# One hybrid layer step: SSD, forgetting attention, gated feed-forward, norms

A Trainium2 kernel in Tile, and a series of changes to it. Each change is traced through the code, then its result is given.

The kernel processes 2048 prompt tokens in four parts of 512, together with one tile of 8 × 16 sample tokens. For each part `a_head` normalises the inputs into split high/low windows, and `a_body` multiplies them with weights that pass through the 2-slot tag `craw` and the 3-slot tag `cmw`. Attention scores and weighted sums, the SSD chunks and the sample attention are generators that one loop interleaves by step counts, exchanging data through DRAM tiles such as `mix_d`. An output projection and the feed-forward parts follow. Tile derives every semaphore from the data dependencies, while `manual_schedule` holds the tensor, Vector, Scalar and GpSimd instructions of its block in code order.

## The inputs

The reference program's inputs, by name, type and shape:

~~~text
x_prompt: float32 [1, 2048, 1024]
x_sample: float32 [8, 16, 1024]
cache_fox_k: float32 [1, 8, 512, 8, 64]
cache_fox_v: float32 [1, 8, 512, 8, 64]
cache_fox_logf: float32 [1, 8, 512, 8]
state_ssd: float32 [1, 8, 8, 64, 128]
state_ssd_conv: float32 [1, 8, 3, 1024]
state_ffn_conv: float32 [1, 8, 2, 5632]
norm1_g: float32 [1, 1024]
w_in: float32 [1, 1024, 3088]
ssd_conv_w: float32 [1, 4, 1024]
ssd_conv_b: float32 [1, 1024]
ssd_dt_bias: float32 [1, 8]
ssd_a_log: float32 [1, 8]
ssd_d: float32 [1, 8]
ssd_norm_g: float32 [1, 512]
fox_f_bias: float32 [1, 8]
w_out: float32 [1, 1024, 1024]
norm2_g: float32 [1, 1024]
w_up: float32 [1, 1024, 5632]
ffn_conv_w: float32 [1, 3, 5632]
ffn_conv_b: float32 [1, 5632]
w_down: float32 [1, 2816, 1024]
final_norm_g: float32 [1024]
~~~

## The kernel

This version passes the check below. Parts that the changes do not touch are left out, as marked.

~~~python
from contextlib import ExitStack
import concourse.bass as bass
import concourse.tile as tile
from concourse import mybir
from concourse.masks import make_identity
from concourse._compat import with_exitstack
F32 = mybir.dt.float32
F32R = mybir.dt.float32r
BF16 = mybir.dt.bfloat16
AF = mybir.ActivationFunctionType
ALU = mybir.AluOpType
AX = mybir.AxisListType
PSUM = bass.MemoryType.PSUM
DRAM = bass.MemoryType.DRAM
P = 128
D = 1024
KT = D // P
SEQ = 2048
NB = 8
NT = 16
PAST = 512
TOK = SEQ + NB * NT
NTILE = TOK // P
SMP = NTILE - 1
H = 8
HD = 64
FF = 2816
NFF = FF // P
EPS = 1e-6
NEG = -1.0e30
C_Z, C_X, C_DT, C_Q, C_K, C_V, C_F = 0, 512, 1536, 1544, 2056, 2568, 3080
PAD1 = 4
PAD2 = 2
NPART = 4
FPARTS = [
# ... lines 36 to 39 left out
GRP = 2
KB = 4
DQ = "sass"
YB = 9
WB = 6
XB = 1
QB = 4
PB = 5
WA = 3
LEAD = 4
def win_width(w, pad):
    return pad + (w[1] - w[0]) + (P if w[2] else 0)
def win_tiles(w):
    return [c for c in range(w[0] // P, w[1] // P)] + ([SMP] if w[2] else [])
@with_exitstack
def hybrid_step(ctx: ExitStack, tc: tile.TileContext, i: dict, o: dict):
    nc = tc.nc
    V, S, G, T = nc.vector, nc.scalar, nc.gpsimd, nc.tensor
    dma, dW, dS, dA = ({"s": nc.sync, "a": nc.scalar, "g": nc.gpsimd}[x].dma_start for x in DQ)
    ctx.enter_context(nc.allow_non_contiguous_dma(reason="small layout moves"))
    dram = ctx.enter_context(tc.tile_pool(name="dram", bufs=1, space=DRAM))
    q1_d = dram.tile([H, 2, HD, SEQ], F32, name="q1_d")
    q2_d = dram.tile([H, 68, SEQ], F32, name="q2_d")
    k1_d = dram.tile([H, 2, HD, SEQ], F32, name="k1_d")
    k2_d = dram.tile([H, 68, SEQ], F32, name="k2_d")
    qs_d = dram.tile([4, P, P], F32, name="qs_d")
    z_d = dram.tile([NTILE, P, 512], F32, name="z_d")
    xb_d = dram.tile([NTILE, P, 8, P], F32, name="xb_d")
    mix_d = dram.tile([NTILE, P, KT, P], F32, name="mix_d")
    h_d = dram.tile([NTILE, P, D], F32, name="h_d")
    ac_d = dram.tile([NTILE, H, P], F32, name="ac_d")
    sf_d = dram.tile([2, NB, H, PAST], F32, name="sf_d")
    kT_d = o["p_fox_kT"]
    const = ctx.enter_context(tc.tile_pool(name="const", bufs=1))
    ident = const.tile([P, P], F32, name="ident")
    make_identity(nc, ident)
    mhalf = const.tile([P, 4], F32, name="mhalf")
    V.memset(mhalf, -0.5)
    B = ExitStack()
    cb = B.enter_context(tc.tile_pool(name="cb", bufs=1, side="right"))
    ones = cb.tile([P, P], F32, name="ones")
    V.memset(ones, 1.0)
    g1c = cb.tile([P, KT], F32, name="g1c")
    nc.scalar.dma_start(g1c, i["g1c"])
    def split(src, hi, lo, heng, leng):
        if heng is S:
            S.copy(hi, src)
        else:
            heng.tensor_copy(hi, src)
        leng.tensor_sub(lo, src, hi.bitcast(F32))
    def split2(src, hi, lo, leng):
        S.copy(hi, src)
        m = src.shape[1] // 2
        for c in (slice(0, m), slice(m, 2 * m)):
            leng.tensor_sub(lo[:, c], src[:, c], hi[:, c].bitcast(F32))
    def rsq(ss, n):
        G.tensor_scalar(ss, ss, 1.0 / n, EPS, op0=ALU.mult, op1=ALU.add)
        G.tensor_tensor(ss, ss, mhalf[:, 0:ss.shape[1]], op=ALU.pow)
    def mm3(ps, whi, wlo, wt, W, n):
        for k in range(n):
            T.matmul(ps[:, :W], whi(k), wt[:, 0, k, :W], start=k == 0, stop=False)
            T.matmul(ps[:, :W], whi(k), wt[:, 1, k, :W], start=False, stop=False)
            T.matmul(ps[:, :W], wlo(k), wt[:, 0, k, :W], start=False, stop=k == n - 1)
    def h3(ap):
        return ap.rearrange("p (h d) -> p h d", h=8)
    def b8(ap):
        return ap.unsqueeze(2).to_broadcast([P, 8, 64])
    A = ExitStack()
    bp = B.enter_context(tc.tile_pool(name="b", bufs=1, side="right"))
    psb = B.enter_context(tc.tile_pool(name="psb", bufs=1, space=PSUM, side="right"))
    ap_ = A.enter_context(tc.tile_pool(name="a", bufs=1, reuse_waits="tile"))
    psa = A.enter_context(tc.tile_pool(name="psa", bufs=1, space=PSUM, reuse_waits="tile"))
    def at(shape, tag, bufs, dt=F32):
        return ap_.tile(shape, dt, tag=tag, name=tag, bufs=bufs)
    def mmt():
        return psa.tile([P, 512], F32, tag="mm", name="mm", bufs=3)
    def tpt():
        return psa.tile([P, 512], F32, tag="mm", name="tp", bufs=3)
    def bt_(shape, tag, bufs, dt=F32):
        return bp.tile(shape, dt, tag=tag, name=tag, bufs=bufs)
    def pss():
        return psb.tile([P, 512], F32, tag="s", name="s", bufs=4)
    wins_of = {}
    def part_windows(p):
        t0 = p * 512
        return [(t0, t0 + 256, False), (t0 + 256, t0 + 512, p == 0)]
    def a_head(p):
        first = p == 0
        prev = wins_of[p - 1][-1] if p else None
        wins_of[p] = []
        todo = []
        for e, w in enumerate(part_windows(p)):
            todo.append((e, w, w[0] // P, 2, PAD1, i["xTw"][w[0] // 256]))
            if w[2]:
                todo.append((e, w, SMP, 1, PAD1 + w[1] - w[0], i["xTs"]))
        def load(e, w, c0, n, col, xsrc):
            xTs = []
            for kk in range(0, KT, 4):
                xT = at([P, 4, 256], "qk" if first and e and n == 2 else "xT", 2)
                dma(xT[:, :, :n * P], xsrc[:, kk:kk + 4])
                xTs.append(xT)
            return xTs
        def sizes_by_columns(n, xTs):
            sq = []
            for kk in range(2):
                sq.append(bt_([P, 4 * 264], "k12", KB)[:, 0:D].rearrange("p (k t) -> p k t", k=4))
                S.activation(sq[kk][:, :, :n * P], xTs[kk][:, :, :n * P], AF.Square)
            pz = tpt()
            for c in range(n):
                for k in range(KT):
                    T.matmul(pz[:, c:c + 1], sq[k // 4][:, k % 4, c * P:(c + 1) * P], ones[:, 0:1], start=k == 0, stop=k == KT - 1)
            ss = at([P, 2], "ss", 4)
            V.tensor_scalar(ss[:, 0:n], pz[:, 0:n], 1.0 / D, EPS, op0=ALU.mult, op1=ALU.add)
            G.tensor_tensor(ss[:, 0:n], ss[:, 0:n], mhalf[:, 0:n], op=ALU.pow)
            return [ss[:, c:c + 1] for c in range(n)]
        def half_row(n):
            xt = at([P, 512], "xt", XB)
            dma(xt, i["xr"][todo[0][2] + n // 2][:, n % 2 * 512:(n % 2 + 1) * 512])
            return xt
        def diagonals(ss):
            dgs = []
            for x in ss:
                dg = at([P, P], "dg", 2)
                if first:
                    V.tensor_scalar_mul(dg, ident, x)
                else:
                    S.activation(dg, ident, AF.Identity, scale=x)
                dgs.append(dg)
            return dgs
        def rows(e, w, c0, n, col, xsrc, xTs, dgs):
            N = n * P
            if col == PAD1:
                W = win_width(w, PAD1)
                wt = at([P, 2, KT, W], f"nT{e}", 1, F32R)
                if not e and first:
                    V.memset(wt[:, :, :, 0:PAD1].bitcast(F32), 0.0)
                else:
                    pw, pt = wins_of[p][0] if e else prev
                    ed = PAD1 + pw[1] - pw[0]
                    V.tensor_copy(wt[:, :, :, 0:PAD1], pt[:, :, :, ed - PAD1:ed].bitcast(F32))
                wins_of[p].append((w, wt))
            wt = wins_of[p][e][1]
            pr = tpt()
            for c in range(n):
                T.matmul(pr[:, c * P:(c + 1) * P], ones, dgs[c], start=True, stop=True)
            for kk in range(0, KT, 4):
                xT = xTs[kk // 4]
                for k in range(4):
                    V.scalar_tensor_tensor(xT[:, k, :N], xT[:, k, :N], g1c[:, kk + k:kk + k + 1], pr[:, :N],
                                           op0=ALU.mult, op1=ALU.mult)
                split(xT[:, :, :N], wt[:, 0, kk:kk + 4, col:col + N], wt[:, 1, kk:kk + 4, col:col + N], S,
                      V if kk or first else G)
                if not kk:
                    yield
        if first:
            for t in todo:
                xTs = load(*t)
                if t is todo[0]:
                    wload()
                    wload()
                ss = sizes_by_columns(t[3], xTs)
                if t is todo[0]:
                    wsplit()
                dgs = diagonals(ss)
                yield
                for _ in rows(*t, xTs, dgs):
                    pass
                if t is todo[0]:
                    wsplit()
                yield
            return
        xTs = load(*todo[0])
        xt = half_row(0)
        yield
        ss = []
        for n in range(8):
            if n % 2 == 0:
                x = at([P, 2], "ss", 4)
            S.activation(xt, xt, AF.Square, accum_out=x[:, n % 2:n % 2 + 1])
            if n < 7:
                xt = half_row(n + 1)
            if n % 2:
                V.tensor_add(x[:, 0:1], x[:, 0:1], x[:, 1:2])
                rsq(x[:, 0:1], D)
                ss.append(x[:, 0:1])
            yield
        dgs = diagonals(ss[0:2])
        yield
        yield from rows(*todo[0], xTs, dgs)
        xTs = load(*todo[1])
        dgs = diagonals(ss[2:4])
        yield
        yield from rows(*todo[1], xTs, dgs)
        yield
    def gates(p, dtf):
        n = 5 if p == 0 else 4
        cs = [SMP] if p == 0 else []
        t = at([P, 5, 16], "g_t", 1)
        u = at([P, 5, 16], "g_u", 1)
# ... lines 239 to 264 left out
        if p == 0:
            dS(o["logf"][:, SMP], lf[:, 4])
        yield
        yield
        pc = tpt()
        T.matmul(pc[:, 0:64], tri, ld[:, 0:4].rearrange("p c x -> p (c x)"), start=True, stop=True)
        T.matmul(pc[:, 128:192], ones, ld[:, 0:4].rearrange("p c x -> p (c x)"), start=True, stop=True)
        if p == 0:
            T.matmul(pc[:, 64:80], btri, ld[:, 4], start=True, stop=True)
# ... lines 274 to 277 left out
        V.tensor_sub(tp_, ct[:, 1, :, 0:8], ct[:, 0, :, 0:8])
        regs = [(slice(0, 4), slice(4 * p, 4 * p + 4))] + ([(slice(4, 5), slice(SMP, SMP + 1))] if p == 0 else [])
        for a, b in regs:
            V.tensor_copy(dt_t[:, b], t[:, a, 0:8])
# ... lines 282 to 294 left out
        if p == 0:
            dS(ac_d[SMP], ar[32:40])
        nf = at([P, 4, 8], "g_nf", 1)
        for c in range(4):
# ... lines 299 to 315 left out
        pd = tpt()
        T.matmul(pd[:, 0:64], ones, dm.rearrange("p b h -> p (b h)"), start=True, stop=True)
        S.activation(decs.rearrange("p b h -> p (b h)"), pd[:, 0:64], AF.Exp)
        clf = at([P, 512], "xT", 2)
        dma(clf[:, 0:256], i["clf"])
        pc = tpt()
        T.matmul(pc[:, 0:256], tri, clf[:, 0:256], start=True, stop=True)
        T.matmul(pc[:, 256:512], ones, clf[:, 0:256], start=True, stop=True)
        lcs = pc[:, 0:256].rearrange("p (b c h) -> p b c h", c=4, h=8)
        ltt = pc[:, 256:512].rearrange("p (b c h) -> p b c h", c=4, h=8)
# ... lines 326 to 353 left out
    def queue_of_weights():
        q = []
        for p in range(NPART):
            for x in ("v1", 0, "v0", 4, 1, 5, 2, 6, 3, 7, 8, "z0", 9, "z1", 10, 11, 12, 13, 14, 15):
                if isinstance(x, int):
                    q.append((i["w_cm"][x], None))
                else:
                    src, n = {"v1": (i["w_tm0"], 272), "v0": (i["w_tm"][0], 256), "z0": (i["w_tm"][1], 256),
                              "z1": (i["w_tm"][2], 256)}[x]
                    q += [(src[:, 4 * e:4 * e + 4], n) for e in range(2)]
        return q
    wq, raws, tiles, used = queue_of_weights(), [], [], [0]
    def wload():
        src, n = wq[len(raws)]
        raw = at([P, 4 * 272], "craw", 2)
        raw = raw[:, 0:D].rearrange("p (k c) -> p k c", c=P) if n is None else raw[:, 0:4 * n].rearrange("p (k c) -> p k c", c=n)
        dma(raw, src.rearrange("p (k c) -> p k c", c=P) if n is None else src)
        raws.append(raw)
    def wsplit():
        j = len(tiles)
        n = wq[j][1]
        if n is None:
            we = at([P, 2, KT, P], "cmw", WA, F32R)
        else:
            we = at([P, 2, 4, n], "cmw", WA, F32R)
        split2(raws[j], we[:, 0], we[:, 1], G)
        tiles.append(we)
    def pump():
        if len(tiles) < len(raws) and len(tiles) - used[0] < WA:
            wsplit()
        while len(raws) < len(wq) and len(raws) - len(tiles) < 2:
            wload()
    def need(n):
        while len(tiles) < used[0] + n:
            if len(raws) == len(tiles):
                wload()
            wsplit()
        return tiles[used[0]:used[0] + n]
    def a_body(p):
        wins = wins_of[p]
        def proj_tm(n, use):
            wm = need(2)
            for w, wt in wins:
                for c in win_tiles(w):
                    ps = mmt()
                    a = PAD1 + (c * P if c != SMP else w[1]) - w[0]
                    for k in range(KT):
                        we = wm[k // 4][:, :, k % 4]
# ... lines 402 to 410 left out
        def use_v(half):
            def f(ps, c):
                vt = at([P, 256], "ev", 3)
                S.copy(vt, ps[:, 0:256])
                dS(o["v"][c][:, half * 256:(half + 1) * 256], vt)
                if half == 1:
                    V.tensor_copy(dtf[:, 4 if c == SMP else c % 4], ps[:, 256:272])
            return f
        def use_z(half):
            def f(ps, c):
                th = at([P, 256], "ev", 3)
                S.activation(th, ps[:, 0:256], AF.Tanh, scale=0.5)
                zt = at([P, 256], "ev", 3)
                V.scalar_tensor_tensor(zt, th, 1.0, ps[:, 0:256], op0=ALU.add, op1=ALU.mult)
                dS(z_d[c][:, half * 256:(half + 1) * 256], zt)
            return f
        def proj_cm(use, pad):
            wc, = need(1)
            for w, wt in wins:
                W = win_width(w, PAD1) - PAD1 + pad
# ... lines 431 to 468 left out
        def use_x(ct):
            def f(ps, w, W):
# ... lines 471 to 488 left out
                if w[2]:
                    dS(xb_d[SMP, :, ct, :], th[:, 256:384])
                    V.tensor_copy(cs1[:, ct, 3:27], ps[:, W - 24:W])
                if w[1] == SEQ:
# ... lines 493 to 496 left out
        def rest():
            yield from proj_cm(use_qk(0, 0), 0)
            yield from proj_tm(256, use_v(0))
            yield from proj_cm(use_qk(1, 0), 0)
            for pair in range(1, 4):
                yield from proj_cm(use_qk(0, pair), 0)
                yield from proj_cm(use_qk(1, pair), 0)
# ... lines 504 to 615 left out
    def load_k(h, kb):
        k12 = bt_([P, 2, 528], "k12", KB, F32R)
        cc = slice(kb * 512, (kb + 1) * 512)
        dma(k12[:, 0, 0:512].bitcast(F32), k1_d[h].rearrange("a d k -> (a d) k")[:, cc])
        dma(k12[0:68, 1, 0:512].bitcast(F32), k2_d[h, :, cc])
        return k12
    def load_ks(h, kb):
        ks = bt_([P, 512], "ks", 3, F32R)
        dma(ks[0:68].bitcast(F32), k2_d[h, :, kb * 512:(kb + 1) * 512])
        return ks
    def load_v(h, kb):
        vr = bt_([P, 4, P], "v", 3)
        e = h % 2 * HD
        G.memset(vr[:, :, HD - e:2 * HD - e], 1.0)
        dma(vr[:, :, e:e + HD], o["v"][4 * kb:4 * kb + 4, :, h * HD:(h + 1) * HD].rearrange("c p d -> p c d"))
        return vr
    def load_q(h, qb):
        q12 = bt_([P, 2, 512], "q12", QB, F32R)
        cc = slice(qb * 512, (qb + 1) * 512)
        dma(q12[:, 0].bitcast(F32), q1_d[h].rearrange("a d k -> (a d) k")[:, cc])
        dma(q12[0:68, 1].bitcast(F32), q2_d[h, :, cc])
        return q12
    mhs = [cb.tile([P, 4, 68], F32R, name=f"mh{e}") for e in range(2)]
# ... lines 639 to 641 left out
    def s_phase(h, qb, done, rest):
# ... lines 643 to 645 left out
        for kb in range(qb + 1):
            ks = load_ks(h, kb)
            for qi in range(4):
# ... lines 649 to 651 left out
                W = (qi + 1) * P if kb == qb else 512
# ... lines 653 to 660 left out
        if nb > 1:
            M = bt_([P, 4], "M", 2)
            V.tensor_reduce(M, nm[:, :, :nb], op=ALU.min, axis=AX.X)
        else:
            M = nm[:, :, 0]
        mh = mhs[h % 2]
        split(M, mh[:, :, 66], mh[:, :, 67], V, V)
        def shift():
            pt = pss()
            for c in range(4):
                T.transpose(pt[0:68, c * P:(c + 1) * P], mh[:, c].bitcast(F32), ident)
            V.tensor_copy(q12[64:68, 1], pt[64:68])
            done.append(q12)
# ... lines 674 to 676 left out
    def weigh(pv, vr, jj, of, pr, first, last, end):
        m = T.matmul(pv[:, of:512], vr[:, jj], pr[:, :512 - of], start=first, stop=last)
        pv_ins.append(m.ins)
        if last:
            end()
    def t_phase(h, qb, q12, yl, dn):
        pv = []
        order = [qb] + list(range(qb))
        def end():
            e = h % 2
            rs, ot = slice(e * 64, e * 64 + 64), slice(64 - e * 64, 128 - e * 64)
            S.copy(yl[rs], pv[0][rs])
            S.copy(dn[rs], pv[0][ot])
            if e:
                for a in range(4):
                    chores.append(lambda cc=slice(a * P, (a + 1) * P): V.reciprocal(dn[:, cc], dn[:, cc]))
                chores.append(norm)
        def norm():
            V.tensor_mul(yl, yl, dn)
            dS(mix_d[4 * qb:4 * qb + 4, :, 4 + h // 2, :].rearrange("c p t -> p c t"), yl.rearrange("p (c t) -> p c t", t=P))
        for kb in order:
            kk = load_k(h, kb)
            vr = load_v(h, kb)
            for jj in range(4):
                of = jj * P if kb == qb else 0
                W = 512 - of
# ... lines 703 to 711 left out
                while len(late) >= (3 if late and late[0][0] == "first" else 2):
                    kind, a, x = late.pop(0)
                    if kind == "first":
                        a.append(psb.tile([P, 512], F32, tag="pv", name="pv", bufs=1))
# ... lines 716 to 718 left out
    def t_rest():
        while late:
            kind, a, x = late.pop(0)
            weigh(a[0], *x)
        while chores:
            chores.pop(0)()
    def attention():
        done, rest = [], []
        heads = [(p, h) for p in range(NPART) for h in range(H)]
        size = [4 * (p + 1) for p, h in heads]
        def scores():
            for p, h in heads:
                yield from s_phase(h, p, done, rest)
            rest.pop()()
        ahead = scores()
        at_s, cum = 0, 0
        for n, (p, h) in enumerate(heads):
            if h % 2 == 0:
                yl = bt_([P, 512], "yl", 2)
                dn = bt_([P, 512], "rdb", 2)
            if n == 0:
                for _ in range(size[0] + LEAD):
                    next(ahead, None)
                    at_s += 1
                    yield None
            k = 0
            nxt = size[n + 1] if n + 1 < len(heads) else 0
            for _ in t_phase(h, p, done[n], yl, dn):
                k += 1
                if chores:
                    chores.pop(0)()
                while at_s < cum + size[n] + nxt * k // size[n] + LEAD:
                    next(ahead, None)
                    at_s += 1
                yield p
            cum += size[n]
            while len(done) <= n + 1 < len(heads):
                next(ahead, None)
        t_rest()
    def sample_attention():
# ... lines 759 to 773 left out
        HW = (PAST + NT) // 2
# ... lines 775 to 787 left out
        for b in range(NB):
# ... lines 789 to 792 left out
            for a in range(2):
                kt = bt_([P, 2, PAST + NT], "k12", KB)
                dma(kt[:, :, 0:PAST], i["ckT"][b, 2 * a:2 * a + 2].rearrange("j p k -> p j k"))
                V.tensor_copy(kt[:, :, PAST:], kTs.rearrange("p j (t b) -> p j b t", b=NB)[:, 2 * a:2 * a + 2, b])
                kT += [kt[:, 0], kt[:, 1]]
            vn = bt_([NT, 512], "yl", 2)
            dma(vn, o["v"][SMP].rearrange("(t b) d -> b t d", b=NB)[b])
            for a in range(2):
                vt = bt_([P, 2, 528], "k12", KB)
                dma(vt[:, :, 0:512], i["cv"][b, a * 256:(a + 1) * 256].rearrange("(c p) d -> p c d", p=P))
                vc += [vt[:, 0], vt[:, 1]]
# ... lines 804 to 833 left out
            yield
            pz = pss()
            for c in range(5):
                for j in range(4):
                    js = slice(j * P, (j + 1) * P)
                    T.matmul(pz[32 * j:32 * j + 32, 0:P], pT[:, c * P + 32 * j:c * P + 32 * j + 32] if c < 4 else pt5[:, 32 * j:32 * j + 32],
                             vc[c][:, js] if c < 4 else vn[:, js], start=c == 0, stop=c == 4, tile_position=(0, 32 * j))
            zs = bt_([P, 64], "zs", 2)
            V.tensor_scalar_mul(zs, pz[:, 0:64], nm[:, 6:7])
            V.scalar_tensor_tensor(zs, pz[:, 64:128], nm[:, 7:8], zs, op0=ALU.mult, op1=ALU.add)
            yield
            pk = pss()
# ... lines 846 to 848 left out
        for h in range(H):
            dS(mix_d[SMP, (h % 2) * 64:(h % 2 + 1) * 64, 4 + h // 2, :], ys[:, h])
    tp = op = pso = None
    wo, ready = [], []
    def out_weights():
        raws = {}
        def load(k):
            raws[k] = op.tile([P, D], F32, tag="raw", name="raw", bufs=2)
            dma(raws[k], i["w_out"][0, k * P:(k + 1) * P, :])
        load(0)
        load(1)
        yield ("wait", 3)
        for k in range(KT):
            w = op.tile([P, 2, D], F32R, tag="wo", name="wo", bufs=KT)
            split(raws[k], w[:, 0], w[:, 1], G, G)
            wo.append(w)
            if k + 2 < KT:
                load(k + 2)
            yield ("wait", 2)
    def out_rows(c):
        mr = op.tile([P, KT, P], F32, tag="raw", name="raw", bufs=2)
        parts = [slice(0, KT - 1), slice(KT - 1, KT)] if 12 <= c < 16 else [slice(0, KT)]
        for ks in parts:
            dA(mr[:, ks], mix_d[c][:, ks])
        yield
        mx = op.tile([P, 2, KT, P], F32R, tag="mx", name="mx", bufs=2)
        for ks in parts:
            split(mr[:, ks], mx[:, 0, ks], mx[:, 1, ks], S, V)
        yield mx
    def out_proj(c, after=None, mx=None, nxt=None):
        if mx is None:
            g = out_rows(c)
            next(g)
            mx = next(g)
        y = op.tile([P, D], F32, tag="y", name="y", bufs=1)
        dA(y, i["xr"][c])
        ps = [pso.tile([P, 512], F32, tag="dn", name="dn") for _ in range(2)]
        def part(e, k):
            cc = slice(e * 512, (e + 1) * 512)
            T.matmul(ps[e], mx[:, 0, k], wo[k][:, 0, cc], start=k == 0, stop=False)
            T.matmul(ps[e], mx[:, 0, k], wo[k][:, 1, cc], start=False, stop=False)
            T.matmul(ps[e], mx[:, 1, k], wo[k][:, 0, cc], start=False, stop=k == KT - 1)
        with tc.issue_after(after) if after is not None else ExitStack():
            if c >= 12 and c != SMP:
                for k in range(KT):
                    for e in range(2):
                        part(e, k)
            else:
                for e in range(2):
                    for k in range(KT):
                        part(e, k)
                        if k % 2:
                            yield 1.36
                        if e and k == 4 and nxt is not None:
                            ready.append(next(nxt))
        for e in range(2):
            cc = slice(e * 512, (e + 1) * 512)
            V.tensor_add(y[:, cc], y[:, cc], ps[e])
        dS(h_d[c], y)
    ys_ = {}
    nwin = []
    def prep(w, early=False):
        W = win_width(w, PAD2)
        wt = nTp.tile([P, 2, KT, W], F32R, tag="nT", name="nT")
# ... lines 913 to 919 left out
        for c in win_tiles(w):
            col = PAD2 + c * P - w[0] if c != SMP else sb
            nt = tp.tile([P, D], F32, tag="nt", name="nt")
            ss = tp.tile([P, 2], F32, tag="ss", name="ss")
            if early:
                dA(nt, h_d[c])
                for e in range(2):
                    jk = tp.tile([P, 512], F32, tag="ac0", name="ac")
                    S.activation(jk, nt[:, e * 512:(e + 1) * 512], AF.Square, accum_out=ss[:, e:e + 1])
                V.tensor_add(ss[:, 0:1], ss[:, 0:1], ss[:, 1:2])
                src = nt
            else:
                src = yp.tile([P, D], F32, tag="y", name="y")
                dA(src, h_d[c])
                ys_[c] = src
                S.activation(nt, src, AF.Square, accum_out=ss[:, 0:1])
            rsq(ss[:, 0:1], D)
            V.scalar_tensor_tensor(nt, src, ss[:, 0:1], g2B, op0=ALU.mult, op1=ALU.mult)
            for kk in range(2):
                ptt = psm.tile([P, 4, P], F32, tag="mm", name="tp")
                for k in range(4):
                    T.transpose(ptt[:, k, :], nt[:, (4 * kk + k) * P:(4 * kk + k + 1) * P], ident)
                split(ptt, wt[:, 0, 4 * kk:4 * kk + 4, col:col + P], wt[:, 1, 4 * kk:4 * kk + 4, col:col + P], S, V)
        nwin.append((w, wt))
    def load_w(src):
        raw = rp.tile([P, D], F32, tag="raw", name="raw")
        dW(raw, src)
        wr = bp3.tile([P, 2, D], F32R, tag="w", name="wr", bufs=WB)
        split(raw, wr[:, 0], wr[:, 1], S, G)
        return wr
    def up(f, wg, ht, base, w, wt):
        W = win_width(w, PAD2)
# ... lines 952 to 954 left out
        for e in range(2):
            ct = f + e * NFF
            ps = psm.tile([P, 512], F32, tag="mm", name="mm")
            wc = wg[e].rearrange("p a (k c) -> p a k c", c=P)
            mm3(ps, lambda k: wc[:, 0, k, :], lambda k: wc[:, 1, k, :], wt, W, KT)
            ac = tp.tile([P, 512], F32, tag=f"ac{e}", name="ac")
            S.activation(ac[:, :off], ps[:, PAD2:W], AF.Identity, scale=cw2[:, ct, 2:3], bias=cw2[:, ct, 3:4])
            for j in range(2):
                V.scalar_tensor_tensor(ac[:, 0:n], ps[:, j:j + n], cw2[:, ct, j:j + 1], ac[:, 0:n], op0=ALU.mult, op1=ALU.add)
            if w[2]:
# ... lines 965 to 970 left out
                V.tensor_copy(cs2[:, ct, 2:18], ps[:, W - 16:W])
            acc.append(ac)
        silu = S.activation(acc[0][:, :off], acc[0][:, :off], AF.Silu)
        V.tensor_mul(acc[0][:, :off], acc[0][:, :off], acc[1][:, :off])
        split(acc[0][:, :off], ht[:, 0, base:base + off], ht[:, 1, base:base + off], V, V)
        return silu.ins
    def down(g, tiles):
        for n, c in enumerate(tiles):
            for e in range(2):
                cc = slice(e * 512, (e + 1) * 512)
                ps = psd.tile([P, 512], F32, tag="dn", name="dn")
                ts_ = slice(n * P, (n + 1) * P)
                for x, (ht, wd) in enumerate(g):
                    T.matmul(ps, ht[:, 0, ts_], wd[:, 0, cc], start=x == 0, stop=False)
                    T.matmul(ps, ht[:, 0, ts_], wd[:, 1, cc], start=False, stop=False)
                    T.matmul(ps, ht[:, 1, ts_], wd[:, 0, cc], start=False, stop=x == len(g) - 1)
                V.tensor_add(ys_[c][:, cc], ys_[c][:, cc], ps)
    def finish(c):
        y = ys_.pop(c)
        nt = tp.tile([P, D], F32, tag="nt", name="nt")
        ss = tp.tile([P, 2], F32, tag="ss", name="ss")
        S.activation(nt, y, AF.Square, accum_out=ss[:, 0:1])
        rsq(ss[:, 0:1], D)
        for e in range(2):
            cc = slice(e * 512, (e + 1) * 512)
            V.scalar_tensor_tensor(y[:, cc], y[:, cc], ss[:, 0:1], gfB[:, cc], op0=ALU.mult, op1=ALU.mult)
            dS(o["y"][c][:, cc], y[:, cc])
    def ffn_part(x):
        part = FPARTS[x]
        tiles = [c for w in part for c in win_tiles(w)]
        wins = [nwin[-2], nwin[-1]] if x == 0 else [nwin[-1]]
        last = x == len(FPARTS) - 1
        for f0 in range(0, NFF, GRP):
            fs = range(f0, f0 + GRP)
            hts, wgs = {}, {}
            def begin(f):
                hts[f] = bp3.tile([P, 2, len(tiles) * P], F32R, tag="ht", name="ht", bufs=4)
                wgs[f] = [load_w(i["w_up"][f + e * NFF]) for e in range(2)]
            def one_up(f, k):
                return up(f, wgs[f], hts[f], k * len(win_tiles(part[0])) * P, *wins[k])
            if f0 == 0 or f0 + GRP >= NFF:
                for f in fs:
                    begin(f)
                    ins = one_up(f, 0)
                if f0 == 0 and x == 0:
                    with tc.issue_after(ins):
                        for c in tiles:
                            ys_[c] = yp.tile([P, D], F32, tag="y", name="y")
                            dA(ys_[c], h_d[c])
                if f0 == 0 and x > 0:
                    prep(part[1])
                    wins.append(nwin[-1])
                for f in fs:
                    one_up(f, 1)
# ... lines 1025 to 1037 left out
    head0 = a_head(0)
    next(head0)
    next(head0)
    tri = cb.tile([P, P], F32, name="tri")
    G.affine_select(tri, ones, pattern=[[1, P]], compare_op=ALU.is_ge, fill=0.0, base=0, channel_multiplier=-1)
    blkb = cb.tile([P, NB], F32, name="blkb")
    V.tensor_reduce(blkb, ident.rearrange("p (t b) -> p b t", b=NB), op=ALU.add, axis=AX.X)
    blk2 = cb.tile([P, NT, NB], F32, name="blk2")
    V.tensor_copy(blk2, blkb[:, None, :].to_broadcast([P, NT, NB]))
    blk2 = blk2.rearrange("p t b -> p (t b)")
    btri = cb.tile([P, P], F32, name="btri")
    G.affine_select(btri, blk2, pattern=[[1, P]], compare_op=ALU.is_ge, fill=0.0, base=0, channel_multiplier=-1)
    o3 = ones.rearrange("p (b t) -> p b t", t=NT)
    bh3 = cb.tile([P, 8, NT], F32, name="bh3")
    G.affine_select(bh3, o3, pattern=[[-NT, 8], [0, NT]], compare_op=ALU.is_ge, fill=0.0, base=0, channel_multiplier=1)
    G.affine_select(bh3, bh3, pattern=[[NT, 8], [0, NT]], compare_op=ALU.is_ge, fill=0.0, base=NT - 1, channel_multiplier=-1)
    identb = cb.tile([P, P], BF16, name="identb")
    V.tensor_copy(identb, ident)
    maskT = cb.tile([P, P], BF16, name="maskT")
    V.memset(maskT, 0.0)
    G.affine_select(maskT, maskT, pattern=[[-1, P]], compare_op=ALU.is_ge, fill=NEG, base=0, channel_multiplier=1)
    cw1 = cb.tile([P, 8, 5], F32, name="cw1")
    dma(cw1, i["cw1"])
    V.tensor_scalar_mul(cw1, cw1, 0.5)
    b16 = cb.tile([P, 16], F32, name="b16")
    dma(b16[:, 0:8], i["ssd_dt_bias"][0:1, :].to_broadcast([P, 8]))
    dma(b16[:, 8:16], i["fox_f_bias"][0:1, :].to_broadcast([P, 8]))
    abc = cb.tile([P, 8], F32, name="abc")
# ... lines 1066 to 1068 left out
    dbc = cb.tile([P, 8], F32, name="dbc")
    dma(dbc, i["ssd_d"][0:1, :].to_broadcast([P, 8]))
    ngB = cb.tile([P, 512], F32, name="ngB")
    dma(ngB, i["ssd_norm_g"][0:1, :].to_broadcast([P, 512]))
    cs1 = cb.tile([P, 8, 27], F32, name="cs1")
    dt_t = cb.tile([P, NTILE, 8], F32, name="dt_t")
    acs = cb.tile([P, NTILE, 8], F32, name="acs")
    te = cb.tile([P, NTILE, 8], F32, name="te")
    ea = cb.tile([P, NTILE, 8], F32, name="ea")
    dec = cb.tile([P, 16, 8], F32, name="dec")
    decs = cb.tile([P, NB, 8], F32, name="decs")
    car = cb.tile([P, 8], F32, name="car")
    V.memset(car, 0.0)
    nfs = cb.tile([8, 2, P], F32, name="nfs")
    sst = cb.tile([P, 512], F32, name="sst")
    V.memset(sst, 0.0)
    sc1 = cb.tile([P, 8, 3, NB], F32, name="sc1")
# ... lines 1086 to 1096 left out
    def constant_rows():
        cst = bt_([2, 2, 512], "q12", QB)
        V.memset(cst[:, 0], 1.0)
        V.memset(cst[:, 1], 0.0)
        for row, v in ((q2_d[:, 64:66], 0), (q2_d[:, 66:68], 1), (k2_d[:, 66:68], 0)):
            for c in range(4):
                dma(row.rearrange("h r k -> r h k")[:, :, c * 512:(c + 1) * 512], cst[:, v:v + 1].to_broadcast([2, H, 512]))
    def chain(*gs):
        for g in gs:
            yield from g
    def chunks(*cs):
        return chain(*(ssd_chunk(c) for c in cs))
    def part_steps(p):
        body = bodies[p]
        hd = a_head(p + 1) if p + 1 < NPART else None
        for k, c in enumerate(body):
            if c is None:
                break
            if hd and (k >= 8 and k % 2 == 0 and k <= 24 or k == 40):
                next(hd)
            yield c
        if not hd:
            return
        next(hd)
        yield ("wait", 1)
        next(hd)
        yield ("wait", 3)
        next(hd)
        yield ("wait", 1)
        next(hd)
        bodies.append(a_body(p + 1))
        for c in bodies[p + 1]:
            if c is None:
                return
            yield c
    def out_steps():
        A.close()
        open_out()
        yield from out_weights()
        cs = [SMP] + list(range(11))
        g = out_rows(cs[0])
        next(g)
        yield ("wait", 3)
        mx = next(g)
        for n, c in enumerate(cs):
            g = out_rows(cs[n + 1]) if n + 1 < len(cs) else None
            if g:
                next(g)
            yield from out_proj(c, None, mx, g)
            mx = ready.pop() if g else None
    F = ExitStack()
    O = ExitStack()
    def open_out():
        nonlocal tp, op, pso
        tp = F.enter_context(tc.tile_pool(name="t3", bufs=2, reuse_waits="tile"))
        op = O.enter_context(tc.tile_pool(name="op", bufs=1, reuse_waits="tile"))
        pso = O.enter_context(tc.tile_pool(name="pso", bufs=3, space=PSUM, reuse_waits="tile"))
    fill = [(0, 157.0, 20), (1, 140.0, 80), (2, 140.0, 172), (3, 69.0, 216), (4, 132.0, 318)]
    sides = {0: (sample_attention, 6 * NB + 1), 1: (lambda: chunks(SMP, 0, 1), 45), 2: (lambda: chunks(2, 3, 4, 5, 6), 61),
             3: (lambda: chunks(*range(7, 16)), 109)}
    with tc.manual_schedule(engines={e.engine for e in (T, V, S, G)}):
        bodies = [a_body(0)]
        for k, c in enumerate(bodies[0]):
            if c is None:
                break
            if k < 4:
                next(head0)
            pump()
            if k == 12:
                constant_rows()
        att = attention()
        n = hold = 0
        stage, credit = 0, 0.0
        gen = part_steps(0)
        side, given, total, cnt, side_p = None, 0, 0, 0, -1
        for u in att:
            if u is None:
                credit += 3.0
            else:
                if u != side_p:
                    for _ in side or ():
                        pass
                    side_p = u
                    f, total = sides[u]
                    side, given, cnt = f(), 0, 0
                n += 1
                cnt += 1
                while given < total * cnt // (32 * (u + 1)):
                    next(side, None)
                    given += 1
                if hold:
                    hold -= 1
                    continue
                if gen is not None:
                    start = fill[stage - 1][2] if stage else 0
                    credit += fill[stage][1] / (fill[stage][2] - start)
            while gen is not None and credit > 0 and not hold:
                c = next(gen, None)
                if stage < 4:
                    pump()
                if c is None:
                    stage += 1
                    gen = (part_steps(stage) if stage < NPART else out_steps()) if stage < len(fill) else None
                elif isinstance(c, tuple):
                    hold = c[1]
                else:
                    credit -= c
        for _ in side:
            pass
        if gen is not None:
            for _ in gen:
                pass
    B.close()
    one = F.enter_context(tc.tile_pool(name="o3", bufs=1, side="right", reuse_waits="tile"))
    g2B = one.tile([P, D], F32, name="g2B")
    dA(g2B, i["norm2_g"][0:1, :].to_broadcast([P, D]))
    yp = F.enter_context(tc.tile_pool(name="y3", bufs=YB, side="right", reuse_waits="tile"))
    nTp = F.enter_context(tc.tile_pool(name="nT2", bufs=2, side="right", reuse_waits="tile"))
    psm = F.enter_context(tc.tile_pool(name="psm3", bufs=5, space=PSUM, side="right", reuse_waits="tile"))
    for w, cs in zip(FPARTS[0], ((11, 12, 13), (14, 15))):
        prep(w, True)
        for c in cs:
            for _ in out_proj(c, None if c >= 12 else pv_ins[-1]):
                pass
    gfB = one.tile([P, D], F32, name="gfB")
    dA(gfB, i["final_norm_g"].rearrange("(a d) -> a d", a=1).to_broadcast([P, D]))
    cw2 = one.tile([P, 2 * NFF, 4], F32, name="cw2")
    dA(cw2, i["cw2"])
    s2 = tp.tile([P, 2 * NFF, 2, NB], F32, tag="nt", name="s2")
    dA(s2, i["st2"])
    sc2 = one.tile([P, 2 * NFF, 2, NB], F32, name="sc2")
    tm2 = tp.tile([P, 2 * NFF, NB], F32, tag="ac0", name="tm2")
# ... lines 1229 to 1233 left out
    cs2 = one.tile([P, 2 * NFF, 18], F32, name="cs2")
    O.close()
    rp = F.enter_context(tc.tile_pool(name="r3", bufs=3, reuse_waits="tile"))
    bp3 = F.enter_context(tc.tile_pool(name="b3", bufs=1, reuse_waits="tile"))
    psd = F.enter_context(tc.tile_pool(name="psd3", bufs=3, space=PSUM, reuse_waits="tile"))
    for x in range(len(FPARTS)):
        ffn_part(x)
    F.close()
def _lay_in(x):
    import numpy as np
    x = {k: np.asarray(v) for k, v in x.items()}
    def tiles_cm(w):
        n = w.shape[1] // P
        return w.reshape(KT, P, n, P).transpose(2, 1, 0, 3)
    def tiles_tm(w):
        return w.reshape(KT, P, w.shape[1]).transpose(1, 0, 2)
# ... lines 1250 to 1252 left out
    a = {
        "xr": np.concatenate([xp, xs]).reshape(NTILE, P, D),
        "xTw": xp.reshape(8, 256, KT, P).transpose(0, 3, 2, 1),
        "xTs": xs.reshape(P, KT, P).transpose(2, 1, 0),
        "w_cm": np.concatenate([tiles_cm(w[:, C_Q:C_K]), tiles_cm(w[:, C_K:C_V]), tiles_cm(w[:, C_X:C_DT])]).reshape(16, P, D),
        "w_tm0": tiles_tm(np.concatenate([w[:, C_V + 256:C_F], w[:, C_DT:C_Q], w[:, C_F:]], axis=1)),
# ... lines 1259 to 1273 left out
_OUTS = [("y", (NTILE, P, D)), ("v", (NTILE, P, 512)), ("p_fox_kT", (4, P, SEQ)), ("s_fox_kT", (4, P, P)),
# ... lines 1275 to 1277 left out
    def sample(a):
        return a.reshape(NT, NB, *a.shape[1:]).swapaxes(0, 1)
# ... lines 1280 to 1294 left out
def kernel(**inputs):
    import concourse.bacc as _bacc
    import concourse.tile as _tile
    from concourse import mybir as _mybir
    from concourse.bass_utils import run_bass_kernel_spmd as _run
    nc = _bacc.Bacc("TRN2", target_bir_lowering=False, num_devices=1)
    arrays, ins, outs = {}, {}, {}
    for name, a in _lay_in(inputs).items():
        arrays[f"in_{name}"] = a
        ins[name] = nc.dram_tensor(f"in_{name}", a.shape, _mybir.dt.from_np(a.dtype), kind="ExternalInput").ap()
    for name, shape in _OUTS:
        outs[name] = nc.dram_tensor(f"out_{name}", shape, _mybir.dt.float32, kind="ExternalOutput").ap()
    with _tile.TileContext(nc, schedule_with_timeline_sim=True) as tc:
        hybrid_step(tc, ins, outs)
    r = _run(nc, [arrays], core_ids=[0])
    return _lay_out({name: r.results[0][f"out_{name}"] for name, _ in _OUTS})
~~~

## The check

Each version is built for the chip and then run in the instruction-level simulator with its race detector on. The run must end, and the outputs must be finite and agree with the reference within bounds. A version can fail by a data race (a PSUM bank conflict among them), a semaphore race, a deadlock, NaN or inf, wrong values, a read of memory that it has not written, or a refusal by the build. The simulator fills memory that was never written with NaN and refuses most reads of bytes that still belong to an earlier tile. Tile gives a tile its slot at its first write; tiles of one tag take their slots in the order in which the code first writes them, while other ready work may be reordered; a deadlock over slots is found when the kernel is built.

## Change 1, to the kernel above

~~~diff
--- before.py
+++ after.py
@@ -140,14 +140,13 @@
                 xTs.append(xT)
             return xTs
         def sizes_by_columns(n, xTs):
-            sq = []
+            sq = at([P, 2, 4, 256], "cmw", WA)
             for kk in range(2):
-                sq.append(bt_([P, 4 * 264], "k12", KB)[:, 0:D].rearrange("p (k t) -> p k t", k=4))
-                S.activation(sq[kk][:, :, :n * P], xTs[kk][:, :, :n * P], AF.Square)
+                S.activation(sq[:, kk, :, :n * P], xTs[kk][:, :, :n * P], AF.Square)
             pz = tpt()
             for c in range(n):
                 for k in range(KT):
-                    T.matmul(pz[:, c:c + 1], sq[k // 4][:, k % 4, c * P:(c + 1) * P], ones[:, 0:1], start=k == 0, stop=k == KT - 1)
+                    T.matmul(pz[:, c:c + 1], sq[:, k // 4, k % 4, c * P:(c + 1) * P], ones[:, 0:1], start=k == 0, stop=k == KT - 1)
             ss = at([P, 2], "ss", 4)
             V.tensor_scalar(ss[:, 0:n], pz[:, 0:n], 1.0 / D, EPS, op0=ALU.mult, op1=ALU.add)
             G.tensor_tensor(ss[:, 0:n], ss[:, 0:n], mhalf[:, 0:n], op=ALU.pow)
@@ -1154,7 +1153,7 @@
     fill = [(0, 157.0, 20), (1, 140.0, 80), (2, 140.0, 172), (3, 69.0, 216), (4, 132.0, 318)]
     sides = {0: (sample_attention, 6 * NB + 1), 1: (lambda: chunks(SMP, 0, 1), 45), 2: (lambda: chunks(2, 3, 4, 5, 6), 61),
              3: (lambda: chunks(*range(7, 16)), 109)}
-    with tc.manual_schedule(engines={e.engine for e in (T, V, S, G)}):
+    with tc.manual_schedule(engines={e.engine for e in (T, S, V)}):
         bodies = [a_body(0)]
         for k, c in enumerate(bodies[0]):
             if c is None:
~~~

The change moves the squares in `sizes_by_columns` from two `k12` tiles to one `cmw` tile and removes GpSimd from the manually scheduled engines. Two things are to be checked: whether each `sq` of `head0` gets one of the `WA` `cmw` slots without waiting on weights whose last matmul needs that `sq`, and whether `split2`'s GpSimd subtractions, once reorderable, still complete before the pinned matmuls need them.

`head0` is advanced twice before the body. The first `next` first-writes entry 0's `sq` and one `wsplit()` weight, w0; the second adds w1. At k = 0 the third `next` writes entry 1's `sq`, in the slot entry 0's 16 column matmuls gave up. At k = 1 `pump()` sees 2 tiles against 4 raws and splits w2, into the slot of entry 1's `sq`. At k = 2 the SMP entry's `sq` is the sixth `cmw` tile, and w0, w1 and w2 hold all `WA` = 3 slots.

w0 and w1 are the "v1" pair of `need(2)`. `proj_tm` applies them to every tile of `win_tiles(w)`, SMP included, and `rows` fills the SMP columns from `dgs`, hence from `ss`, `pz` and this `sq`. w2 comes after the pair in the weight queue. So `sq` waits for a slot, the slots wait for SMP matmuls, and those wait for `sq`: a deadlock.

`split2`'s subtractions read only the raw tile and the copy's output, and Tile's dependencies hold the matmuls behind them. That place is in order.

Verdict: it deadlocks.

Result: the version deadlocked.

~~~text
DeadlockException: Deadlock detected!
Tile v_2917 (needed by I-2918, InstMemset from kernel.py::628) is waiting for a slot of tag 'v' (without tag= or offset=, a tile's tag is its name) of pool 'b' (bufs=3); all of that tag's slots are held by v_1711, v_2269, v_2756.
Tile xT_719 (needed by I-720, InstDMACopy from kernel.py::319) is waiting for a slot of tag 'xT' (without tag= or offset=, a tile's tag is its name) of pool 'a' (bufs=2); all of that tag's slots are held by xT_325, xT_327.
Tile cmw_329 (needed by I-330, InstActivation from kernel.py::145) is waiting for a slot of tag 'cmw' (without tag= or offset=, a tile's tag is its name) of pool 'a' (bufs=3); all of that tag's slots are held by cmw_134, cmw_159, cmw_306.
[cut]
~~~

## Change 2, to the kernel above

~~~diff
--- before.py
+++ after.py
@@ -140,14 +140,13 @@
                 xTs.append(xT)
             return xTs
         def sizes_by_columns(n, xTs):
-            sq = []
+            sq = at([P, 2, 4, 256], "cmw", WA)
             for kk in range(2):
-                sq.append(bt_([P, 4 * 264], "k12", KB)[:, 0:D].rearrange("p (k t) -> p k t", k=4))
-                S.activation(sq[kk][:, :, :n * P], xTs[kk][:, :, :n * P], AF.Square)
+                S.activation(sq[:, kk, :, :n * P], xTs[kk][:, :, :n * P], AF.Square)
             pz = tpt()
             for c in range(n):
                 for k in range(KT):
-                    T.matmul(pz[:, c:c + 1], sq[k // 4][:, k % 4, c * P:(c + 1) * P], ones[:, 0:1], start=k == 0, stop=k == KT - 1)
+                    T.matmul(pz[:, c:c + 1], sq[:, k // 4, k % 4, c * P:(c + 1) * P], ones[:, 0:1], start=k == 0, stop=k == KT - 1)
             ss = at([P, 2], "ss", 4)
             V.tensor_scalar(ss[:, 0:n], pz[:, 0:n], 1.0 / D, EPS, op0=ALU.mult, op1=ALU.add)
             G.tensor_tensor(ss[:, 0:n], ss[:, 0:n], mhalf[:, 0:n], op=ALU.pow)
@@ -1154,7 +1153,7 @@
     fill = [(0, 157.0, 20), (1, 140.0, 80), (2, 140.0, 172), (3, 69.0, 216), (4, 132.0, 318)]
     sides = {0: (sample_attention, 6 * NB + 1), 1: (lambda: chunks(SMP, 0, 1), 45), 2: (lambda: chunks(2, 3, 4, 5, 6), 61),
              3: (lambda: chunks(*range(7, 16)), 109)}
-    with tc.manual_schedule(engines={e.engine for e in (T, V, S, G)}):
+    with tc.manual_schedule(engines={e.engine for e in (T, S)}):
         bodies = [a_body(0)]
         for k, c in enumerate(bodies[0]):
             if c is None:
~~~

The change puts the squares of `sizes_by_columns` in one `cmw` tile instead of two `k12` tiles and pins only the tensor and scalar engines. Two things are to be checked: whether the `cmw` order of `sq` and `wsplit()` tiles lets each first write find a slot freed by work not depending on it, and whether unpinned Vector and GpSimd work releases `mm` slots as T's order requires.

The code first-writes `cmw` tiles in this order: `sq` of entry 0, weight w0, weight w1, `sq` of entry 1 (k = 0), weight w2 from `pump()` (k = 1), `sq` of the SMP entry (k = 2). Entry 1's `sq` reuses entry 0's slot after its `pz` matmuls, and w2 reuses entry 1's. The sixth tile then meets three slots held by w0, w1 and w2.

`proj_tm` reads w0 and w1 for the SMP tile, from column `PAD1 + w[1] - w[0]` of the second window. `rows` writes those columns after `diagonals(ss)`, and `ss` comes from this `sq`. `proj_cm` takes w2 only after that pair. T is also fixed, so the SMP entry's 8 `pz` matmuls, which lack their operand, stop every matmul behind them. No slot can be freed before the tile that is waiting for one: a deadlock.

`mm` has 3 slots. `pz` is read by `V.tensor_scalar` and `pr` by `V.scalar_tensor_tensor`, both fed by matmuls earlier in T's order. Those releases need no fixed Vector or GpSimd order and do not enter the circle.

Verdict: it deadlocks.

Result: the version deadlocked.

~~~text
DeadlockException: Deadlock detected!
Tile v_2917 (needed by I-2918, InstMemset from kernel.py::628) is waiting for a slot of tag 'v' (without tag= or offset=, a tile's tag is its name) of pool 'b' (bufs=3); all of that tag's slots are held by v_1711, v_2269, v_2756.
Tile cm_5666 (needed by I-5667, InstMemset from kernel.py::578) is waiting for a slot of tag 'cm' (without tag= or offset=, a tile's tag is its name) of pool 'b' (bufs=1); all of that tag's slots are held by cm_5549.
Tile xT_719 (needed by I-720, InstDMACopy from kernel.py::319) is waiting for a slot of tag 'xT' (without tag= or offset=, a tile's tag is its name) of pool 'a' (bufs=2); all of that tag's slots are held by xT_325, xT_327.
[cut]
~~~

## Change 3, to the kernel above

~~~diff
--- before.py
+++ after.py
@@ -1154,7 +1154,7 @@
     fill = [(0, 157.0, 20), (1, 140.0, 80), (2, 140.0, 172), (3, 69.0, 216), (4, 132.0, 318)]
     sides = {0: (sample_attention, 6 * NB + 1), 1: (lambda: chunks(SMP, 0, 1), 45), 2: (lambda: chunks(2, 3, 4, 5, 6), 61),
              3: (lambda: chunks(*range(7, 16)), 109)}
-    with tc.manual_schedule(engines={e.engine for e in (T, V, S, G)}):
+    with tc.manual_schedule(engines={e.engine for e in (T,)}):
         bodies = [a_body(0)]
         for k, c in enumerate(bodies[0]):
             if c is None:
~~~

The change keeps only the tensor engine under `manual_schedule`, leaving Vector, Scalar and GpSimd instructions to the scheduler. Two things are to be checked: whether the shared `mm` tiles are always evacuated by the unpinned engines without waiting on a later matmul in T's fixed order, and whether `k12`, `craw` and `cmw` tiles, first written in code order, always find slots whose releases do not depend on them.

`mm` has 3 slots, filled in T's fixed order. `pz` is read by `V.tensor_scalar(ss[:, 0:n], pz[:, 0:n]`, `pr` by `V.scalar_tensor_tensor`, and a value product by `S.copy(vt, ps[:, 0:256])`, whose `ev` slot the store `dS` frees. Each reads matmuls already ahead of it in T's order. Removing V, S and G from the set takes edges away and adds none. The Trainium skill's PSUM page says only TensorE instructions change the accumulate bits, so with T unmoved the `start`/`stop` groups act alike.

In `head0`, 3 entries write 6 `k12` tiles into `KB` = 4 slots; the last two take the pair that entry 0's 16 matmuls freed. A `craw` slot is freed by `split2`, which needs its DMA and a `cmw` slot; `cmw` slots are freed by matmuls, still in T's order.

A slot goes only to its tag's next tile in code order, so early ready work cannot take one from another tile. Every order the four fixed streams admitted remains allowed, with fewer constraints, so no circle can form.

Verdict: it passes the check.

Result: the version passed the check.

## Change 4, to the kernel above

~~~diff
--- before.py
+++ after.py
@@ -140,14 +140,13 @@
                 xTs.append(xT)
             return xTs
         def sizes_by_columns(n, xTs):
-            sq = []
+            sq = at([P, 2, 4, 256], "cmw", WA)
             for kk in range(2):
-                sq.append(bt_([P, 4 * 264], "k12", KB)[:, 0:D].rearrange("p (k t) -> p k t", k=4))
-                S.activation(sq[kk][:, :, :n * P], xTs[kk][:, :, :n * P], AF.Square)
+                S.activation(sq[:, kk, :, :n * P], xTs[kk][:, :, :n * P], AF.Square)
             pz = tpt()
             for c in range(n):
                 for k in range(KT):
-                    T.matmul(pz[:, c:c + 1], sq[k // 4][:, k % 4, c * P:(c + 1) * P], ones[:, 0:1], start=k == 0, stop=k == KT - 1)
+                    T.matmul(pz[:, c:c + 1], sq[:, k // 4, k % 4, c * P:(c + 1) * P], ones[:, 0:1], start=k == 0, stop=k == KT - 1)
             ss = at([P, 2], "ss", 4)
             V.tensor_scalar(ss[:, 0:n], pz[:, 0:n], 1.0 / D, EPS, op0=ALU.mult, op1=ALU.add)
             G.tensor_tensor(ss[:, 0:n], ss[:, 0:n], mhalf[:, 0:n], op=ALU.pow)
@@ -1154,7 +1153,7 @@
     fill = [(0, 157.0, 20), (1, 140.0, 80), (2, 140.0, 172), (3, 69.0, 216), (4, 132.0, 318)]
     sides = {0: (sample_attention, 6 * NB + 1), 1: (lambda: chunks(SMP, 0, 1), 45), 2: (lambda: chunks(2, 3, 4, 5, 6), 61),
              3: (lambda: chunks(*range(7, 16)), 109)}
-    with tc.manual_schedule(engines={e.engine for e in (T, V, S, G)}):
+    with tc.manual_schedule(engines={e.engine for e in (T, G)}):
         bodies = [a_body(0)]
         for k, c in enumerate(bodies[0]):
             if c is None:
~~~

The change stores the squares of `sizes_by_columns` in one `cmw` tile rather than two `k12` tiles and pins only the tensor and GpSimd engines. Two things are to be checked: whether each `sq` gets a `cmw` slot whose release does not depend on that `sq` through `rows` and `proj_tm`, and whether `split2`'s unpinned `S.copy` can always run before the pinned GpSimd subtractions that read it.

Three `cmw` slots now serve weights and squares. Before the body, `head0` first-writes entry 0's `sq`, then weights w0 and w1. Entry 1's `sq` follows at k = 0 in entry 0's slot. At k = 1 `pump()` finds `len(tiles)` 2 below `len(raws)` 4 and splits w2, taking the slot entry 1's matmuls released. At k = 2 the SMP entry wants its `sq`. S is free to reorder, but a tag's first writes keep code order, so w2 stays ahead and no slot is left.

The release of w0 and w1 needs `proj_tm`'s matmuls on SMP. Those read columns written by `rows`, which needs `dgs`, then `ss`, then `pz`, then this same `sq`. w2 belongs to the next projection in the weight queue. Three slots wait on `sq` and `sq` waits on one of them: a deadlock.

In `split2`, `S.copy(hi, src)` needs a loaded raw and a slot, and w0 to w2 have both. The GpSimd subtractions come after it in code and wait on its output, so that place holds and does not open the circle.

Verdict: it deadlocks.

Result: the version deadlocked.

~~~text
DeadlockException: Deadlock detected!
Tile cm_5666 (needed by I-5667, InstMemset from kernel.py::578) is waiting for a slot of tag 'cm' (without tag= or offset=, a tile's tag is its name) of pool 'b' (bufs=1); all of that tag's slots are held by cm_5549.
Tile xT_719 (needed by I-720, InstDMACopy from kernel.py::319) is waiting for a slot of tag 'xT' (without tag= or offset=, a tile's tag is its name) of pool 'a' (bufs=2); all of that tag's slots are held by xT_325, xT_327.
Tile cmw_329 (needed by I-330, InstActivation from kernel.py::145) is waiting for a slot of tag 'cmw' (without tag= or offset=, a tile's tag is its name) of pool 'a' (bufs=3); all of that tag's slots are held by cmw_134, cmw_159, cmw_306.
[cut]
~~~
